# A change to a kernel

A Trainium2 kernel in raw Bass. Each change is traced through the code before it is run; then its result is given, and at the end why.

## The inputs

From the reference program:

~~~python
D_MODEL = 1024
BATCH = 1
SEQ = 512
DEPTH = 2
HEAD_DIM = 64
FOX_HEADS = 6
DIFF_HEADS = 4
DIFF_QK_DIM = 32
DIFF_V_DIM = 64
DSA_HEADS = 6
DSA_KV_DIM = 64
IDX_HEADS = 4
IDX_DIM = 64
DSA_TOPK = 256
ROPE_THETA = 500000.0
ROPE_FRACTION = 4
Q_BLOCK = 128
NORM_EPS = 1e-6
FFN_HIDDEN = -(-8 * D_MODEL // (3 * 256)) * 256
MIX_WIDTH = FOX_HEADS * HEAD_DIM + DIFF_HEADS * DIFF_V_DIM + DSA_HEADS * HEAD_DIM
SPLIT_SIZES = (
    FOX_HEADS * HEAD_DIM,
    FOX_HEADS * HEAD_DIM,
    FOX_HEADS * HEAD_DIM,
    FOX_HEADS,
    DIFF_HEADS * 2 * DIFF_QK_DIM,
    DIFF_HEADS * 2 * DIFF_QK_DIM,
    DIFF_HEADS * DIFF_V_DIM,
    DSA_HEADS * HEAD_DIM,
    DSA_KV_DIM,
    DSA_KV_DIM,
    IDX_HEADS * IDX_DIM,
    IDX_DIM,
    IDX_HEADS,
)
IN_WIDTH = sum(SPLIT_SIZES)
DEPTH_2 = 1
CHUNK = 64
LEFT_CHUNKS = 8
BAND = LEFT_CHUNKS + 1
ATTN_HEADS = 8
D_ATTN = ATTN_HEADS * HEAD_DIM
MAX_REL = 256
REL_FUTURE = CHUNK - 1
N_REL = REL_FUTURE + MAX_REL + 1
N_BRANCH = 2
def setup_inputs(seed=0):
    out = dict(first_inputs(seed))
    for name, value in second_inputs(seed + 1).items():
        if name != "x":
            out[name + "_2"] = value
    return out
def setup_inputs(seed=0):
    import zlib
    import numpy as np
    out = dict(_drawn_inputs(seed))
    spreads = {}
    factors = {'fox_qn': 5.565,
     'fox_kn': 5.888,
     'diff_qn': 3.655,
     'diff_kn': 3.068,
     'diff_subln': 3.412,
     'dsa_qn': 8.0,
     'dsa_kn': 5.714,
     'mix_norm_gain_2': 3.372,
     'b_gate_2': 5.967,
     'q_gain_2': 8.0,
     'k_gain_2': 8.0,
     'rel_bias_2': 3.531,
     'ssm_lambda_re_2': 64.0,
     'ssm_lambda_im_2': 3.157,
     'ssm_b_re_2': 3.153,
     'ssm_b_im_2': 3.804,
     'ssm_c_re_2': 3.437,
     'ssm_c_im_2': 3.564,
     'b_glu_2': 26.963,
     'group_bias_2': 35.522,
     'expert_bias_2': 36.451,
     'ffn_norm_gain_2': 5.537}
    for name, (base, spread) in spreads.items():
        noise = np.random.default_rng([zlib.crc32(name.encode()), seed]).standard_normal(out[name].shape)
        drawn = base * np.exp(spread * noise) if base else spread * noise
        out[name] = __import__('jax').numpy.asarray(drawn.astype(out[name].dtype))
    for name, factor in factors.items():
        out[name] = (out[name] * factor).astype(out[name].dtype)
    return out
~~~

## The kernel

This version passes the check below. Parts that the changes do not touch are left out, as marked.

~~~python
import math
from contextlib import ExitStack
import concourse.bass as bass
from concourse import mybir
F32 = mybir.dt.float32
F32R = mybir.dt.float32r
ALU = mybir.AluOpType
ACT = mybir.ActivationFunctionType
AX = mybir.AxisListType.X
P = 128
SEQ = 512
TB = SEQ // P
D = 1024
# ... lines 14 to 21 left out
DIFF = 4
# ... lines 23 to 25 left out
TOPK = min(256, SEQ // 4)
# ... lines 27 to 38 left out
GROUPS, GROUP, STATE = 32, 16, 64
ST = GROUPS * STATE // P
SQT = SSM // P
PER = ST // SQT
MOE_G, MOE_E = 4, 4
EXPERTS = MOE_G * MOE_E
ROUTES = MOE_G + EXPERTS
CHOSEN = 2
SPILLS = (CHOSEN * SEQ - EXPERTS) // P
BLOCKS = EXPERTS + SPILLS
SLOTS = BLOCKS * P
# ... lines 50 to 71 left out
    def sem(self, name, ctx):
        s = ctx.enter_context(self.nc.semaphore(name + self.tag))
        self.to_clear.append(s)
        return s
# ... lines 76 to 107 left out
def transpose_split(core, name, src, hi, lo, tiles, gain=None, gain_dram=None, norm=False, ahead=None, rows=None):
    nc = core.nc
    with ExitStack() as st:
# ... lines 111 to 129 left out
        with nc.Block() as block:
# ... lines 131 to 149 left out
            def _(act):
# ... lines 151 to 156 left out
                for k in range(tiles):
                    act.wait_ge(turned, k + 1)
                    if gain is None:
                        nc.scalar.copy(hi[:, k, :], banks[k % 4][:]).then_inc(hi_done, 1)
# ... lines 161 to 206 left out
class FirstChunks:
    def __init__(self, core, name, chunk_dram, ctx):
        self.core, self.dram = core, chunk_dram
# ... lines 210 to 214 left out
    def split_hi(self, act):
        act.wait_ge(self.loaded[0], 16)
        self.core.nc.scalar.copy(self.core.w_hi[0][:], self.core.raw[0][:]).then_inc(self.hi_done, 1)
# ... lines 218 to 221 left out
class NextNorm:
    def __init__(self, core, name, slots, gain_row, banks, ctx):
        self.core, self.slots, self.gain_row, self.banks = core, slots, gain_row, banks
# ... lines 225 to 228 left out
    def half(self, t, h):
        bank = self.banks[2 * (t % 2) + h][:].rearrange("p (k n) -> p k n", n=P)
# ... lines 231 to 260 left out
    def hi(self, act, t):
        for h in range(2):
            bank, hi, _ = self.half(t, h)
            act.wait_ge(self.turned, 2 * t + h + 1)
            self.core.nc.scalar.copy(hi, bank).then_inc(self.hi_done, 1)
    def lo(self, dve, t):
        for h in range(2):
            bank, hi, lo = self.half(t, h)
            dve.wait_ge(self.hi_done, 2 * t + h + 1)
            self.core.nc.vector.tensor_tensor(lo, bank, hi.bitcast(F32), ALU.subtract).then_inc(self.lo_done, 1)
class RouteNorm(NextNorm):
# ... lines 272 to 283 left out
    def out(self, act, t):
        for h in range(2):
# ... lines 286 to 288 left out
            bank = self.banks[2 * (t % 2) + h][:].rearrange("p (k n) -> p k n", n=P)
            self.core.nc.scalar.copy(self.turned_rows[t % 2][:, 4 * h:4 * h + 4, :], bank).then_inc(self.lo_done, 1)
# ... lines 291 to 303 left out
def feed_forward(core, name, groups, w_gate, w_up, w_down, next_chunk, next_gain):
# ... lines 305 to 307 left out
    with ExitStack() as st:
# ... lines 309 to 333 left out
        first = FirstChunks(core, f"{name}_next", next_chunk, st)
        with nc.Block() as block:
            @block.sync
            def _(sp):
# ... lines 338 to 353 left out
                sp.wait_ge(first.loaded[1], 16)
# ... lines 355 to 364 left out
            def _(act):
                def hidden(g, s):
# ... lines 367 to 371 left out
                    for b in range(HB):
                        act.wait_ge(prod_done, HB * g + b + 1)
                        nc.scalar.copy(hid_hi[s][:, b, :], act_t[:, b, :]).then_inc(hid_hi_done, 1)
                def split(g, s, m, sem):
# ... lines 376 to 383 left out
                    nc.scalar.copy(hi_w, raw).then_inc(hi_done, 1)
# ... lines 385 to 453 left out
            def _(pe):
# ... lines 455 to 484 left out
                def step(g, s, first):
# ... lines 486 to 493 left out
MIX_IN = len(MIX_COLS)
MIX_WIDTH = 256
MIX_OUT = 4
MIX_CHUNKS = MIX_IN + MIX_OUT
FOXW = HEAD + 2
IDX_W = (IDX + 2) * HEAD
IDX_ALL = IDX_W + IDX + FOX
PARTS = ((0, 3), (3, 6), (6, KD))
HEADS = FOX + 2 * DIFF + DSA
STEPS = HEADS * TB
# ... lines 504 to 519 stand in the diff
for _n in range(8 * MIX_OUT):
    OUT_AT.setdefault(47 + 3 * _n // 2 if _n < 8 * (MIX_OUT - 1) else LAST, []).append(_n)
MIX_AT = (50, 60)
# ... lines 523 to 530 left out
def stack_step(e):
    a = DIF0 + e
    turned = max(n for n, u in UNIT_AT.items() if u in (head_units(a) if a < DSA0 else head_units(a)[:1]))
# ... lines 534 to 536 left out
def mixer(core, w, layer):
# ... lines 538 to 543 left out
    BLK = range(1, TB)
    with ExitStack() as st:
# ... lines 546 to 560 left out
        work = core.sb("topk_work", [P, sum((i + 1) * P for i in BLK)], ctx=st)
# ... lines 562 to 578 left out
        idx = o_flat[:, 0:TB * IDX_ALL].rearrange("p (t d) -> p t d", t=TB)
        iq_t = [o_flat[:, TB * IDX_ALL + n * SEQ:TB * IDX_ALL + (n + 1) * SEQ] for n in range(2)]
        ik_t = o_flat[:, TB * IDX_ALL + 2 * SEQ:TB * IDX_ALL + 3 * SEQ]
# ... lines 582 to 584 left out
        offs = {i: sum((b + 1) * P for b in range(1, i)) for i in BLK}
        top = {i: work[:, offs[i]:offs[i] + (i + 1) * P] for i in BLK}
# ... lines 587 to 589 left out
        u_hi, u_lo = ([v_[:] for v_ in u_m] + [spent[:, 2 * m + s, :] for s in range(2)] for m, u_m in enumerate((u_hi, u_lo)))
        def sem(name):
            return core.sem(f"mix_{name}", st)
# ... lines 593 to 598 left out
        idx_ready, idx_turned, idx_out = sem("idx_ready"), sem("idx_turned"), sem("idx_out")
# ... lines 600 to 604 left out
        pt_dve, pt_act, valued, stored, inverted = (sem(n) for n in ("pt_dve", "pt_act", "valued", "stored", "inverted"))
        dotted, lam_exped, mixed, sub_squared, sub_meaned, sub_rooted, sub_done = (
            sem(n) for n in ("dotted", "lam_exped", "mixed", "sub_squared", "sub_meaned", "sub_rooted", "sub_done"))
# ... lines 608 to 615 stand in the diff
            order += [("dense", TB * c + t) for c, t, part in DENSE.get(n, ()) if part == 0]
            order += [("out", m) for m in OUT_AT.get(n, ())]
        place = {key: n for n, key in enumerate(order)}
        def bank(kind, i):
            return fill[place[kind, i] % 2]
        def emptied(kind, i):
            return {"dense": evicted, "idx": idx_out, "unit": unit_out, "ot": ot_lo, "out": added}[kind], i + 1
# ... lines 623 to 641 left out
        with nc.Block() as block:
            @block.sync
            def _(sp):
                sp.dma_start(par[:], w["params"][layer].partition_broadcast(P)).then_inc(par_in, 16)
                sp.dma_start(core.lam_init[:], w["lam"][layer].partition_broadcast(P)).then_inc(par_in, 16)
# ... lines 647 to 651 left out
                def copy_rows(e, dst, half, src, rows):
                    to = slice(half * (rows.stop - rows.start), (half + 1) * (rows.stop - rows.start))
                    sp.dma_start(dst[to, :].bitcast(F32), src[rows, :].bitcast(F32)).then_inc(stacked[e % 2], 16)
                def stack_rows(e):
# ... lines 656 to 660 left out
                    if e < 2 * DIFF:
                        for half, (q_m, k_m) in enumerate(((u_hi, u_hi), (u_lo, u_hi), (u_hi, u_lo), (u_lo, u_lo))):
                            copy_rows(e, stack[2 * (e % 2)], half, q_m[q], slice(r0, r1))
                            copy_rows(e, stack[2 * (e % 2) + 1], half, k_m[k], slice(r0, r1))
                    else:
                        for half, q_m in enumerate((u_hi, u_lo)):
# ... lines 667 to 682 left out
                sp.wait_ge(w_loaded[(MIX_CHUNKS + 1) % 2], 16 * ((MIX_CHUNKS + 1) // 2))
            @block.gpsimd
            def _(pool):
# ... lines 686 to 699 left out
                def unit(u):
# ... lines 701 to 746 left out
            def _(act):
                def split_hi(c, h):
# ... lines 749 to 754 left out
                    nc.scalar.copy(w_hi[s][:, cols], w_raw[s][:, cols]).then_inc(hi_done, 1)
# ... lines 756 to 762 left out
                def evict(c, t):
# ... lines 764 to 774 left out
                    elif c in (6, 7):
                        last = nc.scalar.copy(dqk[:, t, (c - 6) * 256:(c - 5) * 256], b[:, 0:256])
                    elif c == 9:
                        last = nc.scalar.copy(sqk[:, t, 0:256], b[:, 0:256])
                    elif c == 10:
                        nc.scalar.copy(sqk[:, t, 256:448], b[:, 0:192])
# ... lines 781 to 791 left out
                def unit_out_of(u):
# ... lines 793 to 800 left out
                    nc.scalar.activation(unit_in[u % 2][0:r, :], bank("unit", u)[0:r, :], ACT.Copy,
                                         scale=core.gain_t[0:r, col:col + 1]).then_inc(unit_out, 1)
                def relu_of(i):
                    for h in range(IDX):
                        m = IDX * (i - 1) + h
                        act.wait_ge(idx_scored, m + 1)
                        if m >= 2:
                            act.wait_ge(weighed, m - 1)
                        nc.scalar.activation(relu[m % 2][:, 0:(i + 1) * P], s_ps[m % 3][:, 0:(i + 1) * P], ACT.Relu,
                                             scale=HEAD ** -0.5).then_inc(relued, 1)
# ... lines 811 to 819 left out
                def copy_pt(n):
# ... lines 821 to 823 left out
                    nc.scalar.copy(prob_t[n % 2][:, 0:width], t_ps[n % 2][:, 0:width]).then_inc(pt_act, 1)
                for h in range(2):
# ... lines 826 to 832 stand in the diff
                    for h in range(2):
                        split_hi(c + 2, h)
                    if c:
                        square(c - 1)
                    if c == 1:
                        act.wait_ge(zed, 1)
                        nc.scalar.activation(e[:], z[:], ACT.Abs).then_inc(logged, 1)
                        act.wait_ge(logged, 1)
# ... lines 841 to 853 stand in the diff
                for t in range(TB):
                    evict(4, t)
# ... lines 856 to 858 left out
                for n in range(LAST + 1):
# ... lines 860 to 863 left out
                    if n in UNIT_AT:
                        unit_out_of(UNIT_AT[n])
                    if n in TURN_AT:
                        k = TURN_AT[n]
                        act.wait_ge(ot_turned, k + 1)
                        nc.scalar.copy(o_hi[:, k, :], bank("ot", k)[:]).then_inc(ot_hi, 1)
                    for c, t, part in DENSE.get(n, ()):
# ... lines 871 to 880 left out
                    for c in SPLIT_AT:
                        if 0 <= n - SPLIT_AT[c] < 2:
                            split_hi(c, n - SPLIT_AT[c])
# ... lines 884 to 890 left out
            def _(dve):
# ... lines 892 to 910 left out
                def sum_squares(p):
                    _, heads, d = group(p)
                    dve.wait_ge(squared, p + 1)
                    sq = squares[:, 0:TB * heads * d].rearrange("p (t h d) -> p (t h) d", t=TB, d=d)
                    nc.vector.tensor_reduce(root[p][:, 0:TB * heads], sq, AX, ALU.add).then_inc(sq_summed, 1)
                def normalise(p, part):
                    v, heads, d = group(p)
                    turned = NORMED[p] >= 6
                    if part == 0:
                        r = root[p][:, 0:TB * heads].rearrange("p (t h) -> p t h", t=TB)
                        dve.wait_ge(rooted, 2 * p + 2)
                        ins = nc.vector.tensor_tensor(v, v, bcast(r.unsqueeze(3), [P, TB, heads, d]), ALU.mult)
                        if turned:
                            link(ins)
                        else:
                            ins.then_inc(normed, 1)
                    elif turned and part == 1:
                        places = {6: ((0, 8, "diff_qn"),), 7: ((0, 8, "diff_kn"),), 9: ((0, 4, "dsa_qn"),),
                                  10: ((0, 2, "dsa_qn"), (2, 1, "dsa_kn"))}[NORMED[p]]
                        for h0, count, name in places:
                            turn = v[:, :, h0:h0 + count, 0:d // 4]
                            gain = par[:, PAR[name]:PAR[name] + d // 4].unsqueeze(1).unsqueeze(1)
                            link(nc.vector.tensor_tensor(turn, turn, bcast(gain, [P, TB, count, d // 4]), ALU.mult))
                        rotate_sines(v, heads, d)
                    elif turned:
                        ins = rotate_rest(v, heads, d)
                        if NORMED[p] == 10:
                            link(ins)
                            ins = nc.vector.tensor_copy(sqk[:, :, (DSA + 1) * HEAD:(DSA + 2) * HEAD], sqk[:, :, DSA * HEAD:(DSA + 1) * HEAD])
                        ins.then_inc(normed, 1)
# ... lines 941 to 950 left out
                def weigh(i):
                    for h in range(IDX):
                        m = IDX * (i - 1) + h
                        dve.wait_ge(relued, m + 1)
                        r = relu[m % 2][:, 0:(i + 1) * P]
                        if h:
                            dve.wait_ge(weighed, m)
                            nc.vector.scalar_tensor_tensor(top[i], r, iw[:, i, h:h + 1], top[i], ALU.mult, ALU.add).then_inc(weighed, 1)
                        else:
                            nc.vector.tensor_scalar(top[i], r, iw[:, i, h:h + 1], 0.0, ALU.mult, ALU.add).then_inc(weighed, 1)
# ... lines 961 to 977 left out
                def store(a):
# ... lines 979 to 981 left out
                    if a < DIF0:
                        dst = o[:, :, a * HEAD:(a + 1) * HEAD]
                    elif a < DSA0:
                        dst = od[:, :, a - DIF0, :]
                    else:
                        dst = o[:, :, (a - DIFF) * HEAD:(a - DIFF + 1) * HEAD]
                    nc.vector.tensor_tensor(dst, o_ps[:].rearrange("p (t d) -> p t d", t=TB),
# ... lines 989 to 1001 left out
                nc.vector.tensor_tensor(z[:], idx[:, :, IDX_W + IDX:IDX_ALL], bcast(fb, [P, TB, FOX]), ALU.add).then_inc(zed, 1)
                idx_heads = idx[:, :, 0:320].rearrange("p t (h d) -> p t h d", d=HEAD)
                rotate_sines(idx_heads, IDX + 1, HEAD)
                link(rotate_rest(idx_heads, IDX + 1, HEAD))
                nc.vector.tensor_copy(idx[:, :, 320:384], idx[:, :, 256:320]).then_inc(idx_ready, 1)
                link(nc.vector.tensor_scalar(iw[:], idx[:, :, IDX_W:IDX_W + IDX], IDX ** -0.5, None, ALU.mult))
                dve.wait_ge(logged, 3)
# ... lines 1009 to 1033 stand in the diff
                        store((n - 7) // TB)
                    if n < STEPS:
                        score_max(n)
                    if 2 <= n < STEPS + 2 and (n - 2) % TB < 2:
                        copy_pt(n - 2)
                    if n in TURN_AT:
                        k = TURN_AT[n]
                        dve.wait_ge(ot_hi, k + 1)
                        nc.vector.tensor_tensor(o_lo[:, k, :], bank("ot", k)[:], o_hi[:, k, :].bitcast(F32),
                                                ALU.subtract).then_inc(ot_lo, 1)
                    if n - 1 in SQUARE_AT:
                        sum_squares(SQUARE_AT[n - 1])
                    for part in range(3):
                        if n - 3 - part in SQUARE_AT:
# ... lines 1048 to 1054 stand in the diff
                    if n in MIX_AT:
                        m = MIX_AT.index(n)
                        dve.wait_ge(stored, DIF0 + 4 * m + 4)
# ... lines 1058 to 1066 left out
                    if n - 3 in MIX_AT:
# ... lines 1068 to 1073 left out
                        dst = o[:, :, c0:c0 + 2 * HEAD].rearrange("p t (m d) -> p t m d", d=HEAD)
                        nc.vector.tensor_tensor(dst, even, bcast(sub_gain[:].unsqueeze(1).unsqueeze(1), [P, TB, 2, HEAD]),
                                                ALU.mult).then_inc(sub_done, 1)
                    for m in OUT_AT.get(n, ()):
# ... lines 1078 to 1080 left out
                        nc.vector.tensor_tensor(x_tc, bank("out", m)[:], x_tc, ALU.add).then_inc(added, 1)
# ... lines 1082 to 1092 left out
            def _(pe):
                def claim(kind, i):
                    n = place[kind, i]
                    if n >= 2:
                        pe.wait_ge(*emptied(*order[n - 2]))
                    return bank(kind, i)
                def dense(c, t, part):
                    m, s, cols = TB * c + t, c % 2, MIX_COLS[c]
                    if part == 0:
                        claim("dense", m)
                    b = bank("dense", m)
                    w_k = [ww[s][:].rearrange("p (k n) -> p k n", k=KD) for ww in (w_hi, w_lo)]
                    for k in range(*PARTS[part]):
                        if c and t == 0 and k % HK == 0:
                            pe.wait_ge(lo_done, 2 * split(c, k // HK))
                        for n, (aw, ww) in enumerate(((h_hi, w_k[0]), (h_lo, w_k[0]), (h_hi, w_k[1]))):
# ... lines 1109 to 1112 left out
                def turn_idx(m):
                    b = claim("idx", m)
                    for t in range(TB):
                        cols = slice(t * P, (t + 1) * P)
                        last = nc.tensor.transpose(b[:, cols], idx[:, t, m * P:(m + 1) * P], ident)
                    last.then_inc(idx_turned, 1)
# ... lines 1119 to 1139 left out
                def score_idx(i):
                    for h in range(IDX):
                        m, r = IDX * (i - 1) + h, slice(HEAD * (h % 2), HEAD * (h % 2 + 1))
                        if m >= 3:
                            pe.wait_ge(relued, m - 2)
                        nc.tensor.matmul(s_ps[m % 3][:, 0:(i + 1) * P], iq_t[h // 2][r, i * P:(i + 1) * P],
                                         ik_t[r, 0:(i + 1) * P], start=True, stop=True).then_inc(idx_scored, 1)
# ... lines 1147 to 1207 left out
                def out(m):
# ... lines 1209 to 1215 left out
                    for k in range(2):
                        for n, (aw, ww) in enumerate(((o_hi, w_k[0]), (o_lo, w_k[0]), (o_hi, w_k[1]))):
                            last = nc.tensor.matmul(b[:], aw[:, 2 * g + k, t * P:(t + 1) * P], ww[:, k, c * 512:(c + 1) * 512],
                                                    start=k == 0 and n == 0, stop=k == 1 and n == 2)
# ... lines 1220 to 1227 stand in the diff
                        m = C_TRI if b == t else C_ONE
# ... lines 1229 to 1244 stand in the diff
                    if t >= TB - 2:
                        for u in (0, 1) if t == TB - 2 else (2, 3):
                            turn_unit(u)
                pe.wait_ge(relued, 3 * IDX)
                for n in range(LAST + 1):
# ... lines 1250 to 1253 left out
                    if n in UNIT_AT:
                        turn_unit(UNIT_AT[n])
                    if n in TURN_AT:
                        turn_out(TURN_AT[n])
                    for c, t, part in DENSE.get(n, ()):
                        dense(c, t, part)
# ... lines 1260 to 1267 left out
def first_block(core, w, layer):
    with ExitStack() as lay:
# ... lines 1270 to 1274 left out
        feed_forward(core, "ffn", FFN_GROUPS, lambda g: w["w_gate"][layer, g], lambda g: w["w_up"][layer, g],
                     lambda g: w["w_down"][layer, g], lambda c: w["w_next"][layer, c], w["gain_next"][layer].partition_broadcast(P))
# ... lines 1277 to 1296 left out
REL_GATE = {n: (EARLY_GATES + n // 2, n % 2) for n in range(28)}
REL_GLU = {28 + n: n for n in range(SQT)}
# ... lines 1299 to 1304 stand in the diff
    nc = core.nc
    const, par2, feature2 = core.const, core.par2, core.feature2
# ... lines 1307 to 1309 left out
    with ExitStack() as st:
# ... lines 1311 to 1348 left out
        u_c = flat(0, 2048).rearrange("p (g n) -> p g n", g=GROUPS)
# ... lines 1350 to 1355 left out
        within = flat(12800, 4096).rearrange("p (g n) -> p g n", g=GROUPS)
# ... lines 1357 to 1389 left out
        def sem(name):
            return core.sem(f"two_{name}", st)
# ... lines 1392 to 1402 left out
        in_turned, in_out, bu, mixed, tabled, turned_back, y_summed, y_out, y_saved, y_back, y_done, gelued = (
            sem(n) for n in ("in_turned", "in_out", "bu", "mixed", "tabled", "turned_back", "y_summed", "y_out", "y_saved",
# ... lines 1405 to 1409 left out
        z_hi, z_lo, glued, zg, s_hi_done, s_lo_done = (sem(n) for n in ("z_hi", "z_lo", "glued", "zg", "s_hi_done", "s_lo_done"))
        gate_done, at_turned, at_hi, at_lo, merged, m_hi_done, m_lo_done = (
# ... lines 1412 to 1417 stand in the diff
        order = [("u", f) for f in range(SQT)] + [("qkv", n) for n in range(6 * TB)]
        order += [("gate", f) for f in range(EARLY_GATES)] + [("unit", 0), ("unit", 1)]
        for n in range(REL_LAST + 1):
            order += [("unit", REL_UNIT_AT[n])] if n in REL_UNIT_AT else []
            order += [("gate", REL_GATE[n][0])] if n in REL_GATE and REL_GATE[n][1] == 0 else []
            order += [("glu", REL_GLU[n])] if n in REL_GLU else []
            order += [("at", REL_AT[n])] if n in REL_AT else []
        order += [("bra", f) for f in range(KD)] + [("brs", f) for f in range(KD)] + [("out", n) for n in range(4 * TB)]
        place = {key: n for n, key in enumerate(order)}
        sums = {key: n + 1 for n, key in enumerate(k for k in order if k[0] not in ("unit", "at"))}
        def bank(kind, i):
            return fill[place[kind, i] % 2]
        def emptied_by(kind, i):
            return {"u": u_out, "qkv": qkv_out, "unit": unit_out, "gate": gate_out, "glu": glu_out, "at": at_lo,
# ... lines 1432 to 1452 left out
        with nc.Block() as block:
            @block.sync
            def _(sp):
# ... lines 1456 to 1460 left out
                for n in range(2):
                    sp.dma_start(step[n * STATE:(n + 1) * STATE, :],
                                 w["log_step2"][n].partition_broadcast(STATE)).then_inc(rates_in, 16)
                sp.dma_start(raw_b.rearrange("p m t c -> p (m t c)"), w["b_own2"]).then_inc(mats_in, 16)
                sp.dma_start(c_t.rearrange("p m t c -> p (m t c)"), w["c_own2"]).then_inc(mats_in, 16)
                sp.dma_start(gain_t[:], w["gain2_t"]).then_inc(gain_in, 16)
                sp.dma_start(core.x_save, core.x[:].rearrange("p t d -> p (t d)")).then_inc(x_out, 16)
# ... lines 1468 to 1476 stand in the diff
                    q_s, k_hi, k_lo = stack[a % 2]
                    for dst, parts in ((q_s, (u_hi[0], u_lo[0])), (k_hi, (u_hi[1], u_hi[1])), (k_lo, (u_lo[1], u_lo[1]))):
                        for n, src in enumerate(parts):
                            sp.dma_start(dst[HEAD * n:HEAD * (n + 1), :].bitcast(F32), src[rows, :].bitcast(F32)).then_inc(stacked[a % 2], 16)
                load(2)
                sp.dma_start(norm.weights[:].rearrange("p k n -> p (k n)"), w["w_route2"]).then_inc(norm.weights_in, 16)
                sp.dma_start(par2[:], w["params2"].partition_broadcast(P)).then_inc(par_in, 16)
# ... lines 1484 to 1491 left out
                for i in range(CH):
                    at = (CH - 1 - i) * GROUP
                    sp.dma_start(u_c[at:at + GROUP], core.u_save.rearrange("(g c) (i n) -> i c g n", c=GROUP, i=CH)[i]).then_inc(u_in, 16)
# ... lines 1495 to 1501 left out
                for i in range(CH):
                    rows = slice(i * GROUP, (i + 1) * GROUP)
                    sp.dma_start(within[rows], core.spread.rearrange("(g c) n -> c g n", c=GROUP)[:, :, i * GROUP:i * GROUP + P]).then_inc(within_in, 16)
# ... lines 1505 to 1508 left out
                for j in range(HEADS2):
                    if j >= 2:
# ... lines 1511 to 1517 stand in the diff
                    if j == 1:
                        load(11)
# ... lines 1520 to 1522 left out
                                         y_c[i * GROUP:(i + 1) * GROUP].rearrange("p (g n) -> p g n", g=GROUPS)).then_inc(y_saved, 16)
                        sp.wait_ge(y_saved, 16 * CH)
# ... lines 1525 to 1531 stand in the diff
                for t in range(TB):
                    for c in range(2):
                        sp.dma_start(x_old[t][c], core.x_save[:, t * D + c * 512:t * D + (c + 1) * 512]).then_inc(x_back, 16)
                norm.load_gain(sp, w["ffn_gain2"].partition_broadcast(P))
# ... lines 1536 to 1539 left out
                w_moe.first(sp)
# ... lines 1541 to 1545 left out
            def _(pool):
# ... lines 1547 to 1558 left out
                def unit(u):
# ... lines 1560 to 1622 left out
            def _(act):
                def split_hi(c, h):
# ... lines 1625 to 1630 left out
                    nc.scalar.copy(w_hi[s][:, cols], w_raw[s][:, cols]).then_inc(hi_done, 1)
                def evict_u(f):
                    act.wait_ge(summed, sums["u", f])
                    nc.scalar.copy(u_t[:, f, :].rearrange("p (i n) -> p i n", i=CH),
                                   bank("u", f)[:].rearrange("p (n i) -> p i n", i=CH)).then_inc(u_out, 1)
                def evict_qkv(n):
# ... lines 1637 to 1641 left out
                    nc.scalar.copy((q, keys, v)[m // 2][:, t, m % 2 * 256:(m % 2 + 1) * 256], bank("qkv", n)[:, 0:256]).then_inc(qkv_out, 1)
# ... lines 1643 to 1677 left out
                def copy_pt(n):
# ... lines 1679 to 1681 left out
                    nc.scalar.copy(prob_t[n % 2][:, 0:width], t_ps[n % 2][:, 0:width]).then_inc(pt_act, 1)
# ... lines 1683 to 1703 left out
                def evict_in(b):
                    m, i = b // SQT, 4 * (b % SQT)
                    act.wait_ge(in_turned, b + 1)
                    nc.scalar.copy(in_t[m][:, i:i + 4, :].rearrange("p i s -> p (i s)"), banks[2 + b % 4][:]).then_inc(in_out, 1)
                def evict_k(b):
# ... lines 1709 to 1711 left out
                    nc.scalar.copy(spread[:, 4 * b:4 * b + 4, (CH - 1) * GROUP:SPREAD],
                                   banks[6 + b % 2][0:2 * GROUP].rearrange("p (i n) -> p i n", i=4)).then_inc(k_out, 1)
                def evict_y(b):
                    act.wait_ge(y_summed, b // 2 + 1)
                    nc.scalar.copy(y_c.rearrange("p (h i b n) -> p h b i n", h=2, b=2, n=NC)[:, b // 2, b % 2],
# ... lines 1717 to 1753 left out
                for n in range(REL_LAST + 1):
                    if 1 <= n <= REL_STEPS:
                        exp(n - 1)
                    if 2 <= n < REL_STEPS + 2 and (n - 2) % TB >= 2:
# ... lines 1758 to 1763 stand in the diff
                        for f in range(SQT):
                            gelu(f)
                    if Z_SPLIT_AT <= n < Z_SPLIT_AT + 2:
                        for k in (0, 1) if n == Z_SPLIT_AT else (2, 3):
                            act.wait_ge(gelued, SQT)
                            act.wait_ge(unit_turned, HEADS2)
                            nc.scalar.copy(s_hi[:, k, :], z[:, k, :]).then_inc(z_hi, 1)
                    if n in REL_GLU:
                        f = REL_GLU[n]
                        act.wait_ge(summed, sums["glu", f])
                        nc.scalar.activation(glu_in[:, f, :], bank("glu", f)[:], ACT.Identity,
                                             bias=feature2[:, F_GLU + f:F_GLU + f + 1]).then_inc(glu_out, 1)
                    if n in REL_AT:
                        k = REL_AT[n]
                        act.wait_ge(at_turned, k + 1)
                        nc.scalar.copy(a_hi[:, k, :], bank("at", k)[:]).then_inc(at_hi, 1)
# ... lines 1780 to 1788 left out
                for k in range(SQT):
# ... lines 1790 to 1792 left out
                    nc.scalar.copy(s_hi[:, k, :].rearrange("p (n i) -> p i n", i=CH),
# ... lines 1794 to 1800 left out
                for f in range(KD):
                    act.wait_ge(merged, f + 1)
                    nc.scalar.copy(m_hi[:, f, :], gate(f)).then_inc(m_hi_done, 1)
# ... lines 1804 to 1816 left out
            def _(dve):
# ... lines 1818 to 1833 left out
                def sum_squares(p):
                    dve.wait_ge(squared, p + 1)
                    nc.vector.tensor_reduce(root[p][:], squares[:].rearrange("p (m d) -> p m d", d=HEAD), AX, ALU.add).then_inc(sq_summed, 1)
                def normalise(p):
                    part = heads_of(p).rearrange("p t (h d) -> p t h d", d=HEAD)
                    r = root[p][:].rearrange("p (t h) -> p t h", t=TB).unsqueeze(3)
                    dve.wait_ge(rooted, 2 * p + 2)
                    nc.vector.tensor_tensor(part, part, bcast(r, [P, TB, 4, HEAD]), ALU.mult).then_inc(normed, 1)
# ... lines 1842 to 2010 left out
                for n in range(REL_LAST + 1):
# ... lines 2012 to 2023 left out
                    if n in REL_AT:
                        k = REL_AT[n]
                        dve.wait_ge(at_hi, k + 1)
                        nc.vector.tensor_tensor(a_lo[:, k, :], bank("at", k)[:], a_hi[:, k, :].bitcast(F32), ALU.subtract).then_inc(at_lo, 1)
# ... lines 2028 to 2030 left out
                for f in range(KD):
                    dve.wait_ge(gate_done, f + 1)
                    dve.wait_ge(summed, sums["bra", f])
                    nc.vector.tensor_tensor(gate(f), bank("bra", f)[:], gate(f), ALU.mult).then_inc(a_gated, 1)
# ... lines 2035 to 2040 left out
                for f in range(KD):
                    dve.wait_ge(gate_done, KD + f + 1)
                    dve.wait_ge(summed, sums["brs", f])
                    nc.vector.tensor_tensor(gate(8 + f), bank("brs", f)[:], gate(8 + f), ALU.mult).then_inc(s_gated, 1)
# ... lines 2045 to 2064 left out
            def _(pe):
                def claim(kind, i):
                    n = place[kind, i]
                    if n >= 2:
                        pe.wait_ge(*emptied_by(*order[n - 2]))
# ... lines 2070 to 2077 left out
                def features(kind, f, c, col, acts, kd, k0, k1):
# ... lines 2079 to 2081 left out
                    for k in range(k0, k1):
                        if c and k % (kd // 2) == 0:
                            pe.wait_ge(lo_done, 2 * split(c, 2 * k // kd))
                        last = three(bank(kind, f)[:], [a[:, k, :] for a in acts], [v[:, k, col:col + P] for v in ww],
# ... lines 2086 to 2123 left out
                def inputs():
                    pe.wait_ge(in_out, 2 * SQT)
                    pe.wait_ge(u_in, 16 * CH)
                    for i in range(ST):
                        for m in range(2):
                            for n in range(2):
                                rows = slice(n * STATE, (n + 1) * STATE)
                                last = nc.tensor.matmul(in_ps[m][i // 8][rows, (i % 8) * NC:(i % 8 + 1) * NC], in_t[m][:, i, rows],
                                                        u_c[:, 2 * i + n, :], start=True, stop=True)
                    last.then_inc(bu, 1)
                def y_of(g):
                    i, n = divmod(g, 2)
                    return banks[4 + 2 * (i // 8) + n][:, (i % 8) * NC:(i % 8 + 1) * NC]
                def outputs_within():
                    pe.wait_ge(within_in, 16 * CH)
# ... lines 2139 to 2145 stand in the diff
                    for i in range(8 * h, 8 * h + 8):
                        for m in range(2):
                            for n in range(2):
                                rows = slice(n * STATE, (n + 1) * STATE)
                                last = nc.tensor.matmul(y_of(2 * i + n), out_m[m][rows, i, 1:POWERS, :].rearrange("p d c -> p (d c)"),
                                                        state[m][rows, i, :], start=False, stop=m == 1 and i % 8 == 7)
                    last.then_inc(y_summed, 1)
                def turn_unit(u):
                    b = claim("unit", u)
# ... lines 2155 to 2252 left out
class ExpertWeights:
    def __init__(self, core, w, ctx):
        self.w = w
        self.core, self.ctx = core, ctx
# ... lines 2257 to 2268 left out
    def first(self, sp):
# ... lines 2270 to 2279 left out
def route(core, w, rows, w_moe, four, one, slot, slot_f, count, spill_of, old):
    nc = core.nc
    with ExitStack() as st:
# ... lines 2283 to 2301 left out
        with nc.Block() as block:
            @block.sync
            def _(sp):
                sp.dma_start(rows[:], core.h_save.rearrange("(t p) d -> p t d", p=P)).then_inc(rows_in, 16)
                sp.dma_start(count[:], w["count"].partition_broadcast(P)).then_inc(count_in, 16)
# ... lines 2307 to 2385 left out
def experts(core, w_moe, rows, slot, slot_f, count, spill_of, four, one, share):
    nc = core.nc
    HK, HD = KD // 2, D // 2
    with ExitStack() as st:
# ... lines 2390 to 2431 left out
        with nc.Block() as block:
            @block.gpsimd
            def _(pool):
# ... lines 2435 to 2441 left out
                for b in range(EARLY, EARLY + 2):
                    nc.gpsimd.dma_start(xb[b % 2], core.moe_in[b * P:(b + 1) * P, :]).then_inc(x_first[b % 2], 16)
            @block.sync
            def _(sp):
# ... lines 2446 to 2454 left out
                for s in range(2):
                    sp.wait_ge(y_out[s], 16 * len(range(s, BLOCKS, 2)))
            @block.scalar
            def _(act):
                def load_x(b):
                    s = b % 2
                    act.dma_start(xb[s], core.moe_in[b * P:(b + 1) * P, :]).then_inc(x_in[s], 16)
# ... lines 2462 to 2483 left out
                def h_hi(b):
# ... lines 2485 to 2488 left out
                    nc.scalar.copy(ht_hi[s][:], ht_ps[:].rearrange("p (k n) -> p k n", k=HB)).then_inc(ht_hi_done, 1)
                def down_hi(b):
# ... lines 2491 to 2494 left out
                    nc.scalar.copy(d_hi[s][:], w_moe.down[s][:]).then_inc(d_hi_done, 1)
# ... lines 2496 to 2501 left out
                def y_half(b):
# ... lines 2503 to 2507 left out
                    nc.scalar.copy(y[s][:, 0:HD], down_ps[0][:]).then_inc(y_act, 1)
# ... lines 2509 to 2744 left out
def build(nc, w, out):
    with ExitStack() as ctx:
        core = Core(nc, ctx)
        core.x = core.sb("x", [P, TB, D])
        core.const = core.sb("const", [P, C_COLS])
        core.par2 = core.sb("par2", [P, PAR2_COLS])
        core.feature2 = core.sb("feature2", [P, FEATURE_COLS])
        core.logit = core.sb("route_logit", [P, TB, ROUTES])
        core.h_save = nc.dram_tensor("h_save", [SEQ, D], F32, kind="Internal").ap()
        core.norm_ss, core.norm_rstd, core.norm_half = (core.sb(f"norm_{n}", [P, TB]) for n in ("ss", "rstd", "half"))
        core.moe_in = nc.dram_tensor("moe_in", [SLOTS, D], F32, kind="Internal").ap()
        core.x_save = nc.dram_tensor("x_save", [P, TB * D], F32, kind="Internal").ap()
        core.u_save = nc.dram_tensor("u_save", [SSM, SEQ], F32, kind="Internal").ap()
        core.y_save = nc.dram_tensor("y_save", [SSM, SEQ], F32, kind="Internal").ap()
        core.spread = nc.dram_tensor("spread", [SSM, SPREAD], F32, kind="Internal").ap()
        core.moe_out = nc.dram_tensor("moe_out", [SLOTS, D], F32, kind="Internal").ap()
        pers = ctx.enter_context(ExitStack())
        core.h_hi, core.h_lo = (core.sb(f"h_{n}", [P, KD, SEQ], F32R, ctx=pers) for n in ("hi", "lo"))
        core.w_hi, core.w_lo = ([core.sb(f"w_{n}{s}", [P, KD * MIX_WIDTH], F32R, ctx=pers) for s in range(2)] for n in ("hi", "lo"))
        core.raw = [core.sb(f"w_raw{s}", [P, KD * MIX_WIDTH], ctx=pers) for s in range(2)]
# ... lines 2765 to 2768 left out
        core.tag = ""
        second_block(core, w, out, pers)
        core.clear()
def load_and_norm(core, w):
    nc = core.nc
    with ExitStack() as st:
# ... lines 2775 to 2780 left out
        first = FirstChunks(core, "start", lambda c: w["w_mix"][0, c], st)
        x_dram = w["x"].rearrange("a (t p) d -> p (a t) d", p=P)
        with nc.Block() as block:
            @block.sync
            def _(sp):
# ... lines 2786 to 2792 left out
                sp.wait_ge(first.loaded[1], 16)
# ... lines 2794 to 2921 left out
~~~

## The check

Each version is built for the chip and then run in the instruction-level simulator with its race detector on. The run must end, and the outputs must be finite and agree with the reference within bounds. A version can fail by a data race, a semaphore race, a deadlock, NaN or inf, wrong values, a read of memory that it has not written, or a refusal by the build. The simulator fills memory that was never written with NaN and refuses most reads of bytes that still belong to an earlier tile.

## Change 1, to the kernel above

~~~diff
--- before.py
+++ after.py
@@ -504,16 +504,16 @@
 DIF0, DSA0 = FOX, FOX + 2 * DIFF
 UNIT_SLOT = tuple(u % 4 for u in range(12)) + (4, 5, 0, 1, 2, 3, 0, 1)
 UNITS = 2 * FOX + 4 + 4
-TOP_EARLY = 3
+TOP_EARLY = 8
 NORMED = (1, 2, 3, 4, 6, 7, 9, 10)
 DENSE = {}
 for _n, _x in enumerate((c, t, part) for c in range(5, MIX_IN) for t in range(TB) for part in range(len(PARTS))):
-    DENSE.setdefault(_n // 3 if _n < 36 else 12 + (_n - 36) * 11 // 12, []).append(_x)
-UNIT_AT = {4: 4, 5: 5, 8: 6, 9: 7, 12: 8, 13: 9, 16: 10, 17: 11, 18: 12, 20: 13, 26: 14, 28: 15, 44: 16, 45: 17, 51: 18, 56: 19}
+    DENSE.setdefault(_n // 3 if _n < 36 else 12 + (_n - 36) * 3 // 4 if _n < 48 else 22 + (_n - 48) * 11 // 12 if _n < 60 else _n - 27, []).append(_x)
+UNIT_AT = {4: 4, 5: 5, 8: 6, 9: 7, 12: 8, 13: 9, 16: 10, 17: 11, 19: 12, 21: 13, 26: 14, 28: 15, 44: 16, 45: 17, 51: 18, 56: 19}
 LOAD_AT = {8: 2, 9: 6, 10: 14, 11: 24, 12: 32, 13: 46, 14: 62}
-SPLIT_AT = {6: 0, 7: 4, 8: 8, 9: 19, 10: 25, 11: 36, 12: 45, 13: 60, 14: 72, MIX_CHUNKS: 83}
+SPLIT_AT = {6: 0, 7: 4, 8: 8, 9: 18, 10: 25, 11: 36, 12: 45, 13: 60, 14: 72, MIX_CHUNKS: 83}
 SQUARE_AT = {0: 3, 8: 4, 12: 5, 34: 6, 44: 7}
-SEARCH_AT = {_n: _j for _j, _n in enumerate(_m for _m in range(44) if _m % TB < 2 or _m in (22, 26, 30, 34))}
+SEARCH_AT = {_n: _j for _j, _n in enumerate((0, 1, 5, 8, 17, 20, 21, 24, 25, 28, 29, 32, 33, 36, 40, 41))}
 LAST = STEPS + 4
 TURN_AT = {45: 0, 46: 1, 48: 2, 55: 3, 65: 4, 68: 5, 77: 6, LAST: 7}
 OUT_AT = {}
@@ -608,8 +608,8 @@
         ot_turned, ot_hi, ot_lo = sem("ot_turned"), sem("ot_hi"), sem("ot_lo")
         out_summed, added, chain = sem("out_summed"), sem("added"), sem("chain")
         stacked = [sem("stacked0"), sem("stacked1")]
-        order = [("dense", n) for n in range(3 * TB)] + [("idx", n) for n in range(3)]
-        order += [("dense", n) for n in range(3 * TB, 5 * TB - 1)] + [("unit", 0), ("unit", 1), ("dense", 5 * TB - 1), ("unit", 2), ("unit", 3)]
+        order = [("dense", n) for n in range(3 * TB - 2)] + [("idx", n) for n in range(3)]
+        order += [("dense", n) for n in range(3 * TB - 2, 5 * TB - 1)] + [("unit", 0), ("unit", 1), ("dense", 5 * TB - 1), ("unit", 2), ("unit", 3)]
         for n in range(LAST + 1):
             order += [("unit", UNIT_AT[n])] if n in UNIT_AT else []
             order += [("ot", TURN_AT[n])] if n in TURN_AT else []
@@ -826,7 +826,13 @@
                     split_hi(1, h)
                 for c in range(3):
                     for t in range(TB):
+                        if c == 2 and t == 2:
+                            for m, dst in enumerate((iq_t[0], iq_t[1], ik_t)):
+                                act.wait_ge(idx_turned, m + 1)
+                                nc.scalar.copy(dst, bank("idx", m)[:]).then_inc(idx_out, 1)
                         evict(c, t)
+                        if c == 2 and t >= 2:
+                            relu_of(t - 1)
                         if c == 0 and t == 0:
                             act.wait_ge(dotted, 1)
                             nc.scalar.activation(dots[:], dots[:], ACT.Exp).then_inc(lam_exped, 1)
@@ -841,13 +847,10 @@
                         nc.scalar.activation(e[:], e[:], ACT.Exp, scale=-1.0).then_inc(logged, 1)
                         act.wait_ge(logged, 2)
                         nc.scalar.activation(e[:], e[:], ACT.Ln, bias=1.0).then_inc(logged, 1)
-                for m, dst in enumerate((iq_t[0], iq_t[1], ik_t)):
-                    act.wait_ge(idx_turned, m + 1)
-                    nc.scalar.copy(dst, bank("idx", m)[:]).then_inc(idx_out, 1)
                 for t in range(TB):
                     evict(3, t)
-                    if t < TB - 1:
-                        relu_of(t + 1)
+                    if t == 0:
+                        relu_of(TB - 1)
                 square(2)
                 for h in range(2):
                     split_hi(5, h)
@@ -1009,25 +1012,27 @@
                 nc.vector.scalar_tensor_tensor(lf[:], z[:], 0.0, e[:], ALU.min, ALU.subtract).then_inc(lf_done, 1)
                 sum_squares(0)
                 normalise(0, 0)
+                weigh(1)
                 sum_squares(1)
-                normalise(1, 0)
                 dve.wait_ge(ones, 3)
                 dve.wait_ge(c_sum, 1)
                 c_of = o_ps[:, 0:TB * FOX].rearrange("p (t h) -> p t h", t=TB).unsqueeze(3)
                 nc.vector.tensor_scalar(fqk[:, :, 0:FOX, HEAD:HEAD + 1], c_of, HEAD ** 0.5, None, ALU.mult).then_inc(c_done, 1)
                 nc.vector.tensor_scalar(fqk[:, :, FOX:2 * FOX, HEAD + 1:HEAD + 2], c_of, -HEAD ** 0.5, None, ALU.mult).then_inc(c_done, 1)
-                for i in BLK:
+                for i in range(2, TB):
                     weigh(i)
+                normalise(1, 0)
                 dve.wait_ge(weighed, 3 * IDX)
                 for i in BLK:
                     diag = top[i][:, i * P:(i + 1) * P]
                     nc.vector.tensor_tensor(diag, diag, const[:, C_ROPE - P:C_ROPE], ALU.add).then_inc(masked, 1)
                 dve.wait_ge(masked, 3)
-                sum_squares(2)
                 for r in range(TOP_EARLY):
                     find(r)
                     take(r)
-                    if r == 0:
+                    if r == TOP_EARLY - 3:
+                        sum_squares(2)
+                    if r == TOP_EARLY - 2:
                         normalise(2, 0)
                 for n in range(LAST + 1):
                     if n >= 7 and n % TB == 3 and n < STEPS + 4:
@@ -1048,7 +1053,7 @@
                             normalise(SQUARE_AT[n - 3 - part], part)
                     if n in SEARCH_AT:
                         (take if SEARCH_AT[n] % 2 else find)(TOP_EARLY + SEARCH_AT[n] // 2)
-                    if n == TB * (TOPK // 8 - TOP_EARLY):
+                    if n == 52:
                         dve.wait_ge(taken, 3 * (TOPK // 8))
                         for i in BLK:
                             nc.vector.tensor_scalar(top[i], top[i], TAKEN_EDGE, NEG, ALU.is_ge, ALU.mult).then_inc(masked, 1)
@@ -1220,8 +1225,16 @@
                     last.then_inc(out_summed, 1)
                 for c in range(3):
                     for t in range(TB):
+                        if c == 2 and t == 2:
+                            pe.wait_ge(idx_ready, 1)
+                            for m in range(3):
+                                turn_idx(m)
                         for part in range(len(PARTS)):
                             dense(c, t, part)
+                        if c == 2 and t >= 2:
+                            if t == 2:
+                                pe.wait_ge(idx_out, 3)
+                            score_idx(t - 1)
                 pe.wait_ge(lf_done, 1)
                 for t in range(TB):
                     for b in range(t + 1):
@@ -1229,16 +1242,11 @@
                         last = nc.tensor.matmul(o_ps[:, t * FOX:(t + 1) * FOX], const[:, m:m + P], lf[:, b, :],
                                                 start=b == 0, stop=b == t)
                 last.then_inc(c_sum, 1)
-                pe.wait_ge(idx_ready, 1)
-                for m in range(3):
-                    turn_idx(m)
                 for t in range(TB):
                     for part in range(len(PARTS)):
                         dense(3, t, part)
-                    if t < TB - 1:
-                        if t == 0:
-                            pe.wait_ge(idx_out, 3)
-                        score_idx(t + 1)
+                    if t == 0:
+                        score_idx(TB - 1)
                 for t in range(TB):
                     for part in range(len(PARTS)):
                         dense(4, t, part)
@@ -1299,6 +1307,7 @@
 REL_SPLIT_AT = {11: 4, 12: 8, 13: 12, 14: 16, 15: 20, 16: 24, 17: 28, 18: 32}
 REL_LOAD_AT = {1: (12,), 2: (13,), 3: (14,), 4: (15,), 5: (16,), 6: (17,), 7: (18,)}
 Z_AT, GELU_AT, Z_SPLIT_AT = 8, 13, 21
+ZERO_AT = 9
 OUT2 = [(c, t) for c in range(2) for t in range(TB)] + [(c, t) for t in range(TB) for c in range(2, 4)]
 REL_AT = {32: 0, 33: 1, 34: 2, REL_LAST: 3}
 def second_mixer(core, w, last):
@@ -1412,6 +1421,7 @@
             sem(n) for n in ("gate_done", "at_turned", "at_hi", "at_lo", "merged", "m_hi_done", "m_lo_done"))
         emptied = sem("emptied")
         stacked = [sem("stacked0"), sem("stacked1")]
+        within_summed = sem("within_summed")
         norm = RouteNorm(core, "m2", [gate1a[:, n * D:(n + 1) * D] for n in range(2)], rel_bias[:, 0:D], banks[2:6],
                          [glu_in[:].rearrange("p f n -> p (f n)")[:, n * D:(n + 1) * D].rearrange("p (k n) -> p k n", k=KD) for n in range(2)],
                          banks[6], route_in, st)
@@ -1468,9 +1478,6 @@
                 def save_u(f):
                     sp.wait_ge(u_out, f + 1)
                     sp.dma_start(core.u_save[f * P:(f + 1) * P, :], u_t[:, f, :]).then_inc(u_saved, 16)
-                def zero_rows(first, last):
-                    for b in range(first, min(last, BLOCKS)):
-                        sp.dma_start(core.moe_in[b * P:(b + 1) * P, :], w["zero"].partition_broadcast(P)).then_inc(emptied, 16)
                 def stack_rows(a):
                     rows = slice(HEAD * (a % 2), HEAD * (a % 2 + 1))
                     sp.wait_ge(unit_lo, a // 2 * 2 + 2)
@@ -1511,7 +1518,7 @@
                         sp.wait_ge(maxed, TB * (j - 1))
                     sp.dma_start(bias[j % 2], w["rel"][j]).then_inc(bias_in[j % 2], 16)
                     if j == 0:
-                        sp.wait_ge(y_summed, 1)
+                        sp.wait_ge(within_summed, 1)
                     if j >= 2:
                         sp.wait_ge(scored, TB * (j - 1))
                     stack_rows(j)
@@ -1525,7 +1532,6 @@
                         sp.dma_start(glu_in[:], core.y_save.rearrange("(f p) n -> p f n", p=P)).then_inc(y_back, 16)
                     for c in REL_LOAD_AT.get(j, ()):
                         load(c)
-                    zero_rows(3 * j, 3 * j + 3)
                 sp.wait_ge(emptied, 16 * BLOCKS)
                 sp.wait_ge(valued, REL_STEPS)
                 sp.wait_ge(x_out, 16)
@@ -1758,6 +1764,9 @@
                         copy_pt(n - 2)
                     if n in REL_UNIT_AT:
                         evict_unit(REL_UNIT_AT[n])
+                    if 0 <= n - ZERO_AT < BLOCKS:
+                        b = n - ZERO_AT
+                        act.dma_start(core.moe_in[b * P:(b + 1) * P, :], w["zero"].partition_broadcast(P)).then_inc(emptied, 16)
                     if n in REL_GATE and REL_GATE[n][1] == 1:
                         evict_gate(REL_GATE[n][0])
                     if n == GELU_AT:
@@ -2139,7 +2148,8 @@
                     pe.wait_ge(k_out, SQT)
                     pe.wait_ge(mixed, 2)
                     for g in range(GROUPS):
-                        nc.tensor.matmul(y_of(g), within[:, g, :], u_c[:, g, :], start=g // 2 % 8 == 0, stop=False)
+                        last = nc.tensor.matmul(y_of(g), within[:, g, :], u_c[:, g, :], start=g // 2 % 8 == 0, stop=False)
+                    last.then_inc(within_summed, 1)
                 def outputs(h):
                     if h == 0:
                         pe.wait_ge(turned_back, 2)
~~~

### Trace

1. Hunks, in order.
 - Constants: `TOP_EARLY` 3→8, the `DENSE` timetable, `UNIT_AT` for units 12 and 13, `SPLIT_AT[9]` 19→18, and `SEARCH_AT`.
 - `order`: the three `idx` entries move from after dense 11 to after dense 9 (banks `fill`).
 - ACT: idx copies and `relu_of(1)`, `relu_of(2)` move into chunk 2, and `relu_of(3)` follows `evict(3, 0)` (`s_ps`, `relu`, `relued`, `weighed`).
 - DVE: `weigh(1)` moves before `sum_squares(1)`, `normalise(1, 0)` follows the other weighs, `sum_squares(2)` moves inside the early search, `normalise(2, 0)` moves to a later round of it, and the final threshold is now written as 52.
 - PE: `turn_idx`, `score_idx(1)` and `score_idx(2)` move into chunk 2.
 - Second mixer: `within_summed` is new, and zeroing of `moe_in` moves from SP to the ACT queue (`emptied`).

2. Search count. `TOPK = min(256, 128) = 128`, so there are 16 rounds. `TOP_EARLY` gives 8, and the 16 entries of `SEARCH_AT` give 8 finds and 8 takes, rounds 8 to 15. The last take is at step 41. The old threshold was 4·(16−3) = 52, so `n == 52` is the same step, after 41. The count holds.

3. `DENSE`.
 - Items 36..47 (chunk 8) give steps 12,12,13 / 14,15,15 / 16,17,18 / 18,19,20.
 - Items 48..59 (chunk 9) give 22,22,23 / 24,25,26 / 27,28,29 / 30,31,32.
 - Items 60..71 (chunk 10) give 33..44, one each.
 - Chunk 9 is split at 18 and 19 into slot 1. Chunk 7, the slot's previous user, ends at 11, and chunk 9 starts at 22.
 - Chunk 10 is split at 25 and 26, and chunk 8 ended at 20. Chunk 11 is split at 36, after chunk 9 ended at 32.

4. Can two unit claims fall inside one unfinished dense group, so that `claim` waits on a bank PE has not finished?
 - Chunk 8 t2 spans 16 to 18 with unit 10 before its part 0 and unit 11 at 17. Unit 12 at 19 comes after t3's claim at 18, so it waits on unit 11.
 - Unit 13 at 21 waits on t3, finished at 20.
 - Units 14 (26) and 15 (28) have dense t2's claim at 27 between them.
 - Unit 16 at 44 lies inside chunk 10 t3, and unit 17 at 45 comes after its last part.
 No group is trapped. Leaving unit 12 at step 18 would have trapped t2.

5. Fill order. PE runs dense 0..9, idx 0..2, dense 10, 11, which matches `order`. Idx 0 sits at place 10 and waits for `evicted` 9 (dense 8). Idx 2 waits for `idx_out` 1, and dense 10 (place 13) waits for idx 1, `idx_out` 2. ACT does `evict(2,1)`, the three idx copies, then `evict(2,2)`. This agrees. The printed DVE lines that raise `idx_ready` come before `dve.wait_ge(logged, 3)`, and `zed` is raised earlier, so that part can advance.

6. ACT in chunk 2 against DVE. Which `weighed` values does ACT need, and who supplies them? `IDX` is 4, since `rotate_sines(idx_heads, IDX + 1, HEAD)` works on `0:320` with 64-wide heads.
 - `relu_of(1)` has m = 0..3. `if m >= 2: act.wait_ge(weighed, m - 1)` gives waits of 1 and 2.
 - DVE after `lf_done` runs `sum_squares(0)`, `normalise(0, 0)`, `weigh(1)`. `squared` 1 comes from `square(0)` at c = 1, already issued. `weigh(1)` waits for `relued` 1..4 and raises `weighed` to 4. ACT passes.
 - At t = 3 ACT runs `evict(2, 3)` and then `relu_of(2)`: m = 4 needs `weighed` 3, m = 5 needs 4, m = 6 needs 5, m = 7 needs 6. The first two pass; m = 6 needs the fifth increment.

7. Where does the fifth increment come from? It is h = 0 of `weigh(2)`. DVE's order is now `weigh(1)`, `sum_squares(1)`, the wait on `ones`, the wait on `c_sum`, two `fqk` writes, then `for i in range(2, TB): weigh(i)`. `sum_squares(1)` opens with `dve.wait_ge(squared, p + 1)`, which is `squared >= 2`.

8. Who raises `squared` to 2? On ACT, `if c: square(c - 1)` runs `square(1)` only at c = 2, after the whole t loop and both `split_hi(4, h)`. The t loop contains `relu_of(2)`. The body of `square` is left out, but `sum_squares(p)` waits for p + 1 over successive p, consistent with one increment per call, and `square(0)` is the only earlier call.
 So ACT waits at m = 6 for `weighed` 5, DVE waits for `squared` 2, and each producer sits behind the other engine's wait. An increment attached to an instruction not yet issued cannot fire.

9. Could PE or another engine break the cycle? PE's `score_idx(2)` needs `relued` up to 5, which is met because ACT reached 6. PE then issues `c_sum` after `lf_done`, but DVE has not got past `squared`. PE goes on to dense 12 and `score_idx(3)`: m = 8 needs `relued` 6 and passes, m = 9 needs 7 and stops. No printed line outside `weigh` raises `weighed`. In the old order `square(1)` preceded every `relu_of`, and DVE's `sum_squares(1)` could proceed. The cycle is new and independent of timing.

10. Remaining places, briefly. Early search r = 5 and 6 now hold `sum_squares(2)` and `normalise(2, 0)`. Their inputs come from ACT `square(2)` after chunk 3, and the pool lines are left out. `within_summed` rises once, on the last matmul of the group, and SP waits for it at j = 0 in place of the first `y_summed`. Whether buffers read by `outputs(0)` are overwritten meanwhile depends on omitted lines. Zeroing has SPILLS = (1024−16)//128 = 7 and BLOCKS = 23, steps 9..31. The total of `emptied` is 16·23, as SP's unchanged wait expects. `REL_LAST` is at least 33, because `REL_AT` has a step 34 entry before it.

11. Weighing. The timetable, bank order and round counts hold. The mutual wait of ACT (`weighed` 5) and DVE (`squared` 2) comes in the first mixer of the first layer, on every schedule, before any output or any of the second-mixer changes. The forecast is a hang. The remaining doubt is the unseen body of `square`.

Verdict before the run: it deadlocks (chance of passing: 3 in 100).

### Result

The version deadlocked.

~~~text
DeadlockException: Deadlock detected!
simulate(): machine quiescent with 54 timeline(s) still parked — deadlock:
  core 0 I-1422: parked on SemWait { wait: SyncWait { sync_type: semaphore, id: 131, ant_name: Some("mix_squared_0"), wait_mode: sem_ge_imm, wait_value: Some(2), wait_reg: None }, receive_overhead_ns: 7 }
  core 0 I-215: parked on SemWait { wait: SyncWait { sync_type: semaphore, id: 128, ant_name: Some("mix_w_lo_done_0"), wait_mode: sem_ge_imm, wait_value: Some(16), wait_reg: None }, receive_overhead_ns: 0 }
  core 0 I-2645: parked on SemWait { wait: SyncWait { sync_type: semaphore, id: 139, ant_name: Some("mix_relued_0"), wait_mode: sem_ge_imm, wait_value: Some(7), wait_reg: None }, receive_overhead_ns: 29 }
~~~

## Trying a fix

Step 8 found it: I-1422 is the DVE wait `mix_squared_0` >= 2; I-2645 is PE's `relued` >= 7 at m = 9. I-215's `w_lo_done` >= 16 is likely downstream. With ACT's order kept, `sum_squares(1)` must follow `weigh(2)`; the patch places it before `weigh(3)`.

~~~diff
--- before.py
+++ after.py
@@ -1014,5 +1014,4 @@
                 normalise(0, 0)
                 weigh(1)
-                sum_squares(1)
                 dve.wait_ge(ones, 3)
                 dve.wait_ge(c_sum, 1)
@@ -1022,4 +1021,6 @@
                 for i in range(2, TB):
                     weigh(i)
+                    if i == 2:
+                        sum_squares(1)
                 normalise(1, 0)
                 dve.wait_ge(weighed, 3 * IDX)
~~~

PE passes `score_idx(2)` on `relued` 5 and raises `c_sum`, so DVE reaches `weigh(2)` and supplies `weighed` 5 and 6. ACT then finishes `relu_of(2)` and issues `square(1)`, which frees `sum_squares(1)` before `relu_of(3)` and `weigh(3)` meet. All counts stay. The risk lies in what the deadlock hid: buffers shared through left-out lines, the moved search rounds, and `within_summed` in the second mixer. Chance of passing: 77 in 100.

The patched version passed the check.

The run confirms that the cycle is gone; the patched version was not run on a chip. The patch cures it: `weigh(2)` no longer waits for `squared` 2. It gives up only the early place of `sum_squares(1)`. Issuing `relu_of(2)` after `square(1)` would also break this cycle by the printed lines; no run tried it. The reading of I-215 guesses at left-out lines; the run did not test it.

## Why change 1 failed

The deciding rule comes from the code and the Trainium skill's PSUM page: ScalarE and VectorE queues are strict FIFO, so neither engine can reach an increment issued behind its own wait. In the original kernel every `relu_of` came in chunk 3, after `square(1)`, which protected these lines. The hang page lists unsatisfiable semaphore waits as a cause. A chip would hang too (not run).

The trace in hindsight. The forecast was right, and steps 6 to 8 decided it. Step 9 also predicted where PE would stop. Step 8 rested on the left-out body of `square`, assumed to raise `squared` once per call; the parked wait agrees with that. Step 10 left open whether buffers that `outputs(0)` reads are overwritten once SP waits for `within_summed`; for the zeroing of `moe_in` it checked the steps and the total. The patched version keeps both hunks and passed the check, though no run tested either hunk alone.

To carry over. When a producer loop with slot waits, such as `relu_of`, is moved on one engine, or its consumer's order changes, run the slot waits to the last trip. Check that the consumer engine reaches each freeing increment without first waiting for something the producer issues after the wait that this increment frees.
